# A change to a kernel

A Trainium2 kernel in Tile. Each change is traced through the code before it is run; then its result is given, and at the end why.

## The inputs

From the reference program:

~~~python
D_MODEL = 1024
BATCH = 1
SEQ = 2048
DEPTH = 1
CONV_WIDTH = D_MODEL // 2
CONV_K = 3
RWKV_WIDTH = D_MODEL - CONV_WIDTH
HEAD_SIZE = 64
RWKV_HEADS = RWKV_WIDTH // HEAD_SIZE
D_DECAY_LORA = 64
D_AAA_LORA = 64
D_GATE_LORA = 128
D_FF = -(-8 * D_MODEL // (3 * 256)) * 256
N_MOD = 6
DEEPNORM_ALPHA = (2.0 * DEPTH) ** 0.25
DEEPNORM_BETA = (8.0 * DEPTH) ** -0.25
LN_EPS = 1e-5
GN_EPS = 64e-5
N_CONV_COLS = 3 * CONV_WIDTH
N_SHIFT_COLS = 3 * RWKV_WIDTH + D_DECAY_LORA + D_AAA_LORA + D_GATE_LORA
N_IN_COLS = N_CONV_COLS + N_SHIFT_COLS
kernel_name = "hymba_conv_rwkv7_deepnorm_adaln"
_drawn_inputs = setup_inputs
def setup_inputs(seed: int = 0) -> dict:
    key = jax.random.key(seed)
    ks = jax.random.split(key, 24)
    def nrm(k, shape, scale):
        return jax.random.normal(k, shape, jnp.float32) * scale
    L, D = DEPTH, D_MODEL
    return {
        "x": nrm(ks[0], (BATCH, SEQ, D), 1.0),
        "c": nrm(ks[1], (BATCH, D), 1.0),
        "w_mod": nrm(ks[2], (L, D, N_MOD * D), 0.1 * D ** -0.5),
        "b_mod": nrm(ks[3], (L, N_MOD * D), 0.02),
        "w_in": nrm(ks[4], (L, D, N_IN_COLS), D ** -0.5),
        "conv_w": nrm(ks[5], (L, CONV_K, CONV_WIDTH), CONV_K ** -0.5),
        "mu_shift": jax.random.uniform(ks[6], (L, N_SHIFT_COLS), jnp.float32),
        "w0": jax.random.uniform(ks[7], (L, RWKV_WIDTH), jnp.float32, -5.0, -1.0),
        "w_decay_up": nrm(ks[8], (L, D_DECAY_LORA, RWKV_WIDTH), 0.1 * D_DECAY_LORA ** -0.5),
        "a0": nrm(ks[9], (L, RWKV_WIDTH), 0.1),
        "a_up": nrm(ks[10], (L, D_AAA_LORA, RWKV_WIDTH), 0.1 * D_AAA_LORA ** -0.5),
        "g_up": nrm(ks[11], (L, D_GATE_LORA, RWKV_WIDTH), D_GATE_LORA ** -0.5),
        "k_k": 0.85 + nrm(ks[12], (L, RWKV_WIDTH), 0.02),
        "k_a": 1.0 + nrm(ks[13], (L, RWKV_WIDTH), 0.02),
        "r_k": nrm(ks[14], (L, RWKV_HEADS, HEAD_SIZE), 0.1),
        "lnx_g": 1.0 + nrm(ks[15], (L, RWKV_WIDTH), 0.02),
        "lnx_b": nrm(ks[16], (L, RWKV_WIDTH), 0.02),
        "w_out": nrm(ks[17], (L, D, D), DEEPNORM_BETA * D ** -0.5),
        "ln1_g": 1.0 + nrm(ks[18], (L, D), 0.02),
        "ln1_b": nrm(ks[19], (L, D), 0.02),
        "w_ffn_in": nrm(ks[20], (L, D, 2 * D_FF), D ** -0.5),
        "w_ffn_out": nrm(ks[21], (L, D_FF, D), DEEPNORM_BETA * D_FF ** -0.5),
        "ln2_g": 1.0 + nrm(ks[22], (L, D), 0.02),
        "ln2_b": nrm(ks[23], (L, D), 0.02),
    }
def setup_inputs(seed=0):
    import zlib
    import numpy as np
    out = dict(_drawn_inputs(seed))
    spreads = {}
    factors = {'w_decay_up': 8.0,
     'a0': 7.069,
     'a_up': 7.212,
     'k_k': 32.986,
     'k_a': 8.0,
     'lnx_g': 23.344,
     'lnx_b': 24.348,
     'ln1_g': 2.793,
     'ln1_b': 2.72,
     'ln2_g': 7.95,
     'ln2_b': 8.219}
    for name, (base, spread) in spreads.items():
        noise = np.random.default_rng([zlib.crc32(name.encode()), seed]).standard_normal(out[name].shape)
        drawn = base * np.exp(spread * noise) if base else spread * noise
        out[name] = __import__('jax').numpy.asarray(drawn.astype(out[name].dtype))
    for name, factor in factors.items():
        out[name] = (out[name] * factor).astype(out[name].dtype)
    return out
~~~

## The kernel

This version passes the check below. Parts that the changes do not touch are left out, as marked.

~~~python
import collections
import functools
import itertools
import math
from contextlib import ExitStack, contextmanager
import concourse.bass as bass
import concourse.tile as tile
from concourse import mybir
from concourse._compat import with_exitstack
F32 = mybir.dt.float32
F32R = mybir.dt.float32r
AF = mybir.ActivationFunctionType
ALU = mybir.AluOpType
AX = mybir.AxisListType
PSUM = bass.MemoryType.PSUM
DRAM = bass.MemoryType.DRAM
P = 128
D = 1024
KT = D // P
S = 2048
DFF = 2816
FT = DFF // P
FK = FT // 2
FFS = [k + h * FK for k in range(FK) for h in range(2)]
NQ = 4
QT = S // NQ
C = 64
NC_Q = QT // C
NHP = 4
HB = 16
HT = 1024
MMB, RBB = 3, 2
ORDER = (
# ... lines 34 to 38 left out
PE_K = (8, 2, 2, 2, 2, 2, 2, 2)
WARM = 13
AT = 8
AHEAD = 3
LAST, LAST2, AHEAD3 = 6, 2, 2
D_M = 2.3
D_M0 = 0.0
D_N, D_H = 9.0, 2.7
D_SS, D_B, D_SC, D_EV, D_W, D_CH, D_PT, D_G = 2.09, 7.34, 4.73, 1.5, 2.2, 1.3, 12.0, 3.34
D_ST, D_NS, D_TR, D_GH = 1.1, 13.0, 2.0, 15.0
D_RB = 3.0
MM = 0.216
ALPHA = 2.0 ** 0.25
LN_EPS = 1e-5
GN_EPS = 64e-5
KAPPA = 0.5 * math.exp(-0.5)
V_W0, V_A0, V_KK, V_KA, V_RK, V_LG, V_LB = 0, 4, 8, 12, 16, 20, 24
V_MU = 28
V_CW = 42
V_LN1G, V_LN1B = 54, 62
V_BMOD = 70
NV = 118
K_ID, K_BLK, K_STRICT, K_INCL, K_ID64, K_RST = 0, 128, 256, 320, 384, 512
NK = 1024
HEADS = slice(0, 64), slice(64, 128)
class Interleave:
    def __init__(self):
        self.now, self.tasks, self.banks = 0.0, [], [0.0] * RBB
    def free(self, n=1):
        return lambda: sorted(self.banks)[n - 1] <= self.now
    def take(self, n=1, lag=None):
        self.banks = sorted(sorted(self.banks)[n:] + [self.now + (D_RB if lag is None else lag)] * n)
    def spawn(self, task, lasting=False):
        self.tasks.append([self.now, None, task, lasting])
    def side(self):
        for t in self.tasks:
            if t[0] <= self.now and (t[1] is None or t[1]()):
                try:
                    cost, wait, *cond = next(t[2])
                except StopIteration:
                    self.tasks.remove(t)
                    return True
                self.now += cost
                t[0], t[1] = self.now + wait, cond[0] if cond else None
                return True
        return False
    def __call__(self, stream, last=True):
        more = True
        while more or any(last or not t[3] for t in self.tasks):
            if self.side():
                continue
            cost = next(stream, 0) if more else None
            if cost == 0:
                more = False
            elif cost is not None:
                self.now += cost
            elif self.tasks and not self.side():
                self.now = min(t for t in [t[0] for t in self.tasks] + self.banks if t > self.now)
class Pools:
    def __init__(self, first, second, early):
        self.pools, self.early = (second, first), early
    def tile(self, shape, dtype, name, tag=None, bufs=1):
        return self.pools[(tag or name) in self.early].tile(shape, dtype, tag=tag or name, name=name, bufs=bufs)
# ... lines 102 to 124 left out
):
# ... lines 126 to 128 left out
    const = ctx.enter_context(tc.tile_pool(name="const", bufs=1))
    dram = ctx.enter_context(tc.tile_pool(name="dram", bufs=1, space=DRAM))
    psum = ctx.enter_context(tc.tile_pool(name="psum", bufs=1, space=PSUM))
    yT = dram.tile([KT, P, S], F32, name="yT")
    h2d = dram.tile([KT, P, S], F32, name="h2d")
    xhd = dram.tile([S, D], F32, name="xhd")
    gtd = dram.tile([D], F32, name="gtd")
    wfs = dram.tile([FT, P, D], F32, name="wfs")
    fd = dram.tile([S // HT, 7, FK, P, 512], F32, name="fd")
    vecs = const.tile([P, NV], F32, name="vecs")
    load(out=vecs, in_=vec)
    cs = const.tile([P, KT], F32, name="cs")
    load(out=cs, in_=cT)
    kst = const.tile([P, NK], F32, name="kst")
    ident = kst[:, K_ID:K_ID + P]
    blk = kst[:, K_BLK:K_BLK + P]
    strict, incl, id64 = (kst[:, k:k + C].unsqueeze(1).to_broadcast([P, NC_Q, C])
                          for k in (K_STRICT, K_INCL, K_ID64))
    rst = kst[:, K_RST:K_RST + QT]
    ones = const.tile([P, P], F32, name="ones")
    dve.memset(ones, 1.0)
    nhalf = const.tile([P, 16], F32, name="nhalf")
    dve.memset(nhalf, -0.5)
    pmod = const.tile([P, 40], F32, name="pmod")
    sh1, sc1p, gt1p, sh2, sc2 = (pmod[:, 8 * i:8 * i + 8] for i in range(5))
    s_c = const.tile([P, KT], F32, name="s_c")
    th_c = const.tile([P, KT], F32, name="th_c")
# ... lines 156 to 159 left out
    def behind(*engines):
        with ExitStack() as stack:
            for eng in engines:
                stack.enter_context(tc.issue_after(next(
                    i for i in reversed(nc.cur_bb.bb.instructions) if i.engine == eng.engine)))
            yield
    def mm_tile(name):
        return psum.tile([P, 512], F32, tag="mm", name=name, bufs=MMB)
    def mod_sums(macc):
        def fetch(j, kt, n):
            w = lnp.tile([P, 512], F32, tag="xr", name=f"wm{j}_{kt}_{n}", bufs=2)
            load(out=w, in_=wmod2[j, kt, :, n * 512:(n + 1) * 512])
            return w
# ... lines 173 to 175 left out
        for (j, kt, n), then in zip(pieces, pieces[1:] + [None]):
            acc, sk, w0 = macc[:, j, n * 512:(n + 1) * 512], s_c[:, kt:kt + 1], w
            w = then and fetch(*then)
            if kt == 0:
                act.activation(acc, w0, AF.Identity, scale=sk)
# ... lines 181 to 184 left out
    def mod_cols(j, acc):
        ps = mm_tile(f"psm{j}")
        for n in range(KT):
            pe.matmul(ps[:, n:n + 1], acc[:, n * P:(n + 1) * P], ones[:, 0:1], start=True, stop=True)
        dve.tensor_tensor(out=pmod[:, j * 8:j * 8 + 8], in0=ps[:, :KT],
                          in1=vecs[:, V_BMOD + j * 8:V_BMOD + j * 8 + 8], op=ALU.add)
    def mod_row(acc, bpool):
        for n in range(2):
            ns = slice(n * 512, (n + 1) * 512)
            ps = mm_tile(f"psm5_{n}")
            pe.matmul(ps, ones, acc[:, ns], start=True, stop=True)
            br = bpool.tile([1, 512], F32, tag="cg", name=f"br{n}", bufs=1)
            load(out=br, in_=rows[4, ns].unsqueeze(0))
            dve.scalar_tensor_tensor(out=br, in0=ps[0:1, :], scalar=1.0, in1=br, op0=ALU.add, op1=ALU.add)
            load(out=gtd[ns].unsqueeze(0), in_=br)
    def split(hi, lo, raw, lo_eng=None):
        act.copy(out=hi, in_=raw)
        (lo_eng or pool).tensor_sub(lo, raw, hi)
    def mm3(ps, lh, ll, rh, rl, start, stop):
        pe.matmul(ps, lh, rh, start=start, stop=False)
        pe.matmul(ps, lh, rl, start=False, stop=False)
        pe.matmul(ps, ll, rh, start=False, stop=stop)
    wp = ctx.enter_context(tc.tile_pool(name="wp", bufs=1))
    hp_ = ctx.enter_context(tc.tile_pool(name="hp", bufs=1))
    lnp = ctx.enter_context(tc.tile_pool(name="lnp", bufs=1))
    done = set()
    s2 = const.tile([P, 8], F32, name="s2")
    b2 = const.tile([P, 8], F32, name="b2")
    def f512(tag, name, bufs, dt=F32):
        return wp.tile([P, 512], dt, tag=tag, name=name, bufs=bufs)
    def half_weight(src, name):
        raw = f512("raw", "r" + name, 3)
        load(out=raw, in_=src)
        wh = f512("wh", "h" + name, 4, F32R)
        wl = f512("wl", "l" + name, 4, F32R)
        split(wh, wl, raw, dve)
        return wh, wl
    def dense(mov, *tiles):
        pss = [mm_tile("d" + name) for _, name in tiles]
        for h in range(2):
            ws = [half_weight(w[:, 4 * h:4 * h + 4, :].rearrange("p k c -> p (k c)"), f"{name}_{h}")
                  for w, name in tiles]
            for k in range(4):
                kk, ks = 4 * h + k, slice(k * P, (k + 1) * P)
                for ps, (wh, wl) in zip(pss, ws):
                    for i, (l, r) in enumerate(((wh, mov[kk][0]), (wh, mov[kk][1]), (wl, mov[kk][0]))):
                        pe.matmul(ps, l[:, ks], r, start=kk == 0 and i == 0, stop=kk == KT - 1 and i == 2)
                        yield MM
        return pss
    def hpair(name):
        return [hp_.tile([P, QT], F32R, tag="hT", name=name + x, bufs=HB) for x in "hl"]
    def temp(name):
        return hp_.tile([P, 512], F32, tag="hT", name=name, bufs=HB)
    def norm_stats(z, u):
        st = lnp.tile([P, 2, 6], F32, tag="st", name="st" + u, bufs=5)
        for n in range(2):
            dve.bn_stats(out=st[:, n, :], in_=z[:, n * 512:(n + 1) * 512])
        return norm_scale(st, u)
    def norm_scale(st, u):
        mv = lnp.tile([P, 2], F32, tag="mv", name="mv" + u, bufs=2)
        dve.bn_aggr(out=mv, in_=st)
        rs = lnp.tile([P, 2], F32, tag="rs", name="rs" + u, bufs=2)
        pool.tensor_scalar(rs[:, 0:1], mv[:, 1:2], LN_EPS, None, ALU.add)
        pool.tensor_tensor(out=rs[:, 0:1], in0=rs[:, 0:1], in1=nhalf[:, 0:1], op=ALU.pow)
        dve.scalar_tensor_tensor(out=rs[:, 1:2], in0=mv[:, 0:1], scalar=-1.0, in1=rs[:, 0:1],
                                 op0=ALU.mult, op1=ALU.mult)
        return rs
    def fetch_y(q):
        buf = lnp.tile([P, 4, D], F32, tag="xz", name=f"yz{q}", bufs=1)
        raws = [buf[:, k // 2, k % 2 * 512:(k % 2 + 1) * 512] for k in range(KT)]
        for k, raw in enumerate(raws):
            load(out=raw, in_=yT[k, :, q * QT:(q + 1) * QT])
        return raws
    def out_proj(q, spawn, raws=None):
        qs = slice(q * QT, (q + 1) * QT)
        ys = []
        for k in range(KT):
            if raws:
                raw = raws[k]
            else:
                raw = lnp.tile([P, QT], F32, tag="xr", name=f"yr{q}_{k}", bufs=2)
# ... lines 266 to 269 left out
        def add(n, mt):
            yield 0, 2.0, run.free()
            run.take()
            pst = psum.tile([P, 4, P], F32, tag="rb", bufs=RBB, name=f"mtt{q}_{n}")
            for a in range(4):
                pe.transpose(pst[:, a, :], mt[:, a * P:(a + 1) * P], ident)
            xs = xz[:, :, n * P:(n + 1) * P]
            dve.scalar_tensor_tensor(out=xs, in0=xs, scalar=ALPHA, in1=pst, op0=ALU.mult, op1=ALU.add)
            yield 0.45, 0
        def norm():
            yield 0, 3.0
            for a in range(4):
                z = xz[:, a, :]
                rs = norm_stats(z, f"a{q}_{a}")
                act.activation(z, z, AF.Identity, scale=rs[:, 0:1], bias=rs[:, 1:2])
                t0 = q * QT + a * P
                load(out=xhd[t0:t0 + P, :], in_=z)
            yield 0, D_N
            hb = lnp.tile([P, KT, P], F32, tag="hb", name=f"hb{q}", bufs=1)
            for a in range(4):
                z = xz[:, a, :]
                t0 = q * QT + a * P
                for n in range(2):
                    yield 0, 0, run.free()
                    run.take(1, D_H + 1)
                    ps = psum.tile([P, 4, P], F32, tag="rb", bufs=RBB, name=f"ht{q}_{a}_{n}")
# ... lines 296 to 306 left out
        for ns in ((0, 1), (2,), (3,), (4,), (5,), (6, 7)):
            pss = yield from dense(ys, *((wout[n], f"o{q}_{n}") for n in ns))
            if ns[0] == 0:
                while q and ("norm", q - 1) not in done:
                    yield None
                xz = lnp.tile([P, 4, D], F32, tag="xz", name=f"xz{q}", bufs=1)
                load(out=xz, in_=x[qs, :].rearrange("(a p) d -> p a d", p=P))
            for n, ps in zip(ns, pss):
                mt = lnp.tile([P, QT], F32, tag="mt", name=f"mt{q}_{n}", bufs=1)
                act.activation(mt, ps, AF.Identity, scale=gt1p[:, n:n + 1])
                spawn(add(n, mt))
        spawn(norm(), True)
    with ExitStack() as ph1:
        rw = Pools(ph1.enter_context(tc.tile_pool(name="rw", bufs=1)),
                   ph1.enter_context(tc.tile_pool(name="rwb", bufs=1, side="right")), EARLY1)
        dsc = ph1.enter_context(tc.tile_pool(name="dsc", bufs=1, space=DRAM))
        omu = rw.tile([P, 14], F32, name="omu")
        dve.tensor_scalar(omu, vecs[:, V_MU:V_MU + 14], -1.0, 1.0, ALU.mult, ALU.add)
        mu = vecs[:, V_MU:V_MU + 14]
        hvec = rw.tile([P, 40], F32, name="hvec")
# ... lines 327 to 337 left out
        uph = rw.tile([P, 512], F32R, name="uph")
        upl = rw.tile([P, 512], F32R, name="upl")
        gu = rw.tile([P, 512], F32, name="gu")
        blkr = rw.tile([P, P], F32R, name="blkr")
        carry = rw.tile([P, 2, 14], F32, name="carry")
        dve.memset(carry, 0.0)
        zcar = rw.tile([P, 4, 2], F32, name="zcar")
        dve.memset(zcar, 0.0)
        Sst = [rw.tile([P, C], F32, name=f"Sst{i}") for i in range(NHP)]
        for i in range(NHP):
            pool.memset(Sst[i], 0.0)
        Gfs = [rw.tile([P, NC_Q, C], F32, name=f"Gf{i}") for i in range(2)]
        Gds = [dsc.tile([8, NC_Q, 16, 16], F32, name=f"Gd{i}") for i in range(2)]
        H16s = [rw.tile([P, NC_Q, C], F32, name=f"H16{i}") for i in range(1)]
        for t in H16s:
            pool.memset(t, 0.0)
        def late_loads():
            load(out=kst, in_=cst)
            raw = f512("raw", "upraw", 3)
            load(out=raw, in_=wup)
            split(uph, upl, raw)
            load(out=gu, in_=gup)
            act.copy(out=blkr, in_=blk)
        def t2k(tag, name, bufs=1, dt=F32):
            return rw.tile([P, QT], dt, tag=tag, name=name, bufs=bufs)
        def shifted(q, ps, i, o):
            a = t2k("A", "A", 1)
            act.activation(a, ps, AF.Identity, scale=omu[:, i:i + 1])
            m = mu[:, i:i + 1]
            dve.scalar_tensor_tensor(out=o[:, 1:QT], in0=ps[:, 0:QT - 1], scalar=m, in1=a[:, 1:QT],
                                     op0=ALU.mult, op1=ALU.add)
            dve.scalar_tensor_tensor(out=o[:, 0:1], in0=carry[:, q % 2, i:i + 1], scalar=m, in1=a[:, 0:1],
                                     op0=ALU.mult, op1=ALU.add)
            act.copy(out=carry[:, 1 - q % 2, i:i + 1], in_=ps[:, QT - 1:QT])
        def c3(ap):
            return ap.rearrange("p (c t) -> p c t", t=C)
        def unit(n, q, hp, r, kx, vx, lo):
# ... lines 375 to 377 left out
            def until(what, i):
                return lambda: i < 0 or (what, i) in done
            def each(f):
                for c in range(NC_Q):
                    for h in range(2):
                        f(c, h, heads[h], heads[1 - h])
            def rb(name, shape=(NC_Q, C)):
                return psum.tile([P, *shape], F32, tag="rb", bufs=RBB, name=name + u)
            cols = slice(hp * P, (hp + 1) * P)
            psz = mm_tile("z" + u)
            psa = psum.tile([P, 512], F32, tag="rb", bufs=RBB, name="a" + u)
# ... lines 389 to 410 left out
            pss = psum.tile([P, NC_Q], F32, tag="rb", bufs=RBB, name="ss" + u)
            each(lambda c, h, hr, kr: pe.matmul(pss[hr, c:c + 1], sq[hr, c * C:(c + 1) * C], ones[hr, 0:1],
                                                start=True, stop=True))
            rn2 = rw.tile([P, NC_Q], F32, tag="rn2", name="rn2" + u, bufs=3)
# ... lines 415 to 419 left out
            BK = rw.tile([P, NC_Q, 2 * C], F32, tag="BK", name="BK" + u, bufs=1)
# ... lines 421 to 431 left out
            Pc = rw.tile([P, NC_Q, C + 1], F32, tag="Pc", name="Pc" + u, bufs=2)
            pool.memset(Pc[:, :, 0:1], 1.0)
            act.activation(Pc[:, :, 1:C + 1], c3(cum), AF.Exp, scale=-KAPPA)
            Ak = rw.tile([P, NC_Q, C], F32, tag="Ak", name="Ak" + u, bufs=1)
            dve.scalar_tensor_tensor(out=Ak, in0=c3(kx), scalar=nkk[:, hp:hp + 1], in1=Pc[:, :, 0:C],
                                     op0=ALU.mult, op1=ALU.mult)
            R = rw.tile([P, NC_Q, C], F32, tag="R", name="R" + u, bufs=2)
            dve.tensor_tensor(out=R, in0=c3(r), in1=Pc[:, :, 1:C + 1], op=ALU.mult)
            VU = rw.tile([P, NC_Q, 2, C], F32, tag="VU", name="VU" + u, bufs=2)
# ... lines 441 to 443 left out
            for h, kr in enumerate(reversed(heads)):
                act.copy(out=VU[kr, :, h, :], in_=ps[kr])
            psb = mm_tile("b" + u)
            pe.matmul(psb, blkr, rkh, start=True, stop=False)
# ... lines 448 to 456 left out
            Np = rw.tile([P, NC_Q, C], F32, tag="Np", name="Np" + u, bufs=2)
            with behind(dve):
                dve.tensor_tensor(out=Np, in0=ps, in1=rn2.unsqueeze(2).to_broadcast([P, NC_Q, C]), op=ALU.mult)
            yield 1.15, D_ST, run.free()
            run.take()
            AV = rw.tile([P, NC_Q, 2, C], F32, tag="AV", name="AV" + u, bufs=2)
            ps1 = rb("at")
            each(lambda c, h, hr, kr: pe.matmul(ps1[hr, c, :], Ak[hr, c, :], ident[hr, hr], start=True, stop=True))
            act.copy(out=AV[:, :, 0, :], in_=ps1)
            yield 1.15, D_ST, run.free()
            run.take()
            ps2 = rb("sk")
            each(lambda c, h, hr, kr: pe.matmul(ps2[kr, c, :], BK[hr, c, first[1 - h]], Ak[hr, c, :],
                                                start=True, stop=True))
            AK = rw.tile([P, NC_Q, C], F32, tag="AK", name="AK" + u, bufs=1)
            dve.tensor_tensor(out=AK, in0=ps2, in1=strict, op=ALU.mult)
            yield 1.15, D_ST
            BT = []
            for c4 in range(2):
                yield 0, 0, run.free()
                run.take()
                t = rw.tile([P, 4, 2 * C], F32, tag="BT", name=f"BT{u}_{c4}", bufs=4)
                ps3 = rb(f"bt{c4}", (4, P))
                for ci in range(4):
                    pe.transpose(ps3[:, ci, :], BK[:, 4 * c4 + ci, :], ident)
                act.copy(out=t, in_=ps3)
                BT.append(t)
                yield 0.45, D_ST
            yield 0, 0, run.free(2)
            run.take(2, 4.5)
# ... lines 487 to 489 left out
            for h in range(2):
                t = rw.tile([P, NC_Q, C], F32, tag="Ym", name=f"Ym{u}_{h}", bufs=4)
                dve.tensor_tensor(out=t, in0=ps4[h], in1=incl, op=ALU.mult)
                Ym.append(t)
            done.add(("bk", n))
            yield 2.3, D_ST, run.free()
            run.take()
            ps5 = rb("x")
            each(lambda c, h, hr, kr: pe.matmul(ps5[hr, c, :], AK[kr, c, :], VU[kr, c, h, :], start=True, stop=True))
            act.copy(out=AV[:, :, 1, :], in_=ps5)
            done.add(("bt", n))
            yield 1.15, 0, until("solve", n - 1)
            H16, Gf, Gd = H16s[0], Gfs[hp % 2], Gds[hp % 2]
            Nd = dsc.tile([8, NC_Q, 16, 16], F32, tag="Nd", name="Nd" + u, bufs=2)
# ... lines 504 to 506 left out
            Ns = rw.tile([P, 256], F32, tag="Ns", name="Ns" + u, bufs=1)
            load(out=Ns, in_=Nd.rearrange("b c s t -> (b c) (s t)").unsqueeze(0).to_broadcast([2, 64, 256]))
            Nv = Ns.rearrange("p (s t) -> p s t", t=16)
            G = rw.tile([P, 8, 16], F32, tag="G", name="G" + u, bufs=1)
            load(out=G.rearrange("p j t -> p (j t)"), in_=ginit)
            pr = rw.tile([P, 512], F32, tag="pr", name="pr" + u, bufs=2)
            yield 0, D_NS
            with behind(dve):
                dve.memset(Ns[:, 0:256:17], 1.0)
            for t in range(1, 16):
                if t % 3 == 1:
                    yield 0, D_TR
                with behind(dve):
                    v = pr[:, :8 * (t + 1)].rearrange("p (j k) -> p j k", k=t + 1)
# ... lines 521 to 524 left out
            for b in range(8):
                load(out=H16[16 * b:16 * b + 16, :, b % 4 * 16:b % 4 * 16 + 16],
                     in_=Gd[b].rearrange("c j t -> j c t"))
            yield 0, D_GH
            LT = rw.tile([P, NC_Q, C], F32, tag="pr", name="LT" + u, bufs=2)
            with behind(dve, act):
                dve.transpose(out=LT.rearrange("p c t -> p (c t)"), in_=H16.rearrange("p c t -> p (c t)"))
                act.copy(out=Gf, in_=H16)
            yield 0, 1.5
            psz = psum.tile([P, NC_Q, C], F32, tag="sv", name="pz" + u, bufs=1)
# ... lines 535 to 537 left out
            Z = rw.tile([P, NC_Q, C], F32, tag="pr", name="Z" + u, bufs=2)
            act.copy(out=Z, in_=psz)
            yield 1.15, 1.6
            psd = psum.tile([P, NC_Q, C], F32, tag="sv", name="pd" + u, bufs=1)
# ... lines 542 to 544 left out
            for b in range(4):
                at = slice(32 * b, 32 * b + 16), slice(0, NC_Q), slice(b % 2 * 32 + 16, b % 2 * 32 + 32)
                act.copy(out=Gf[at], in_=psd[at])
            GT = rw.tile([P, NC_Q, 32], F32, tag="G", name="GT" + u, bufs=1)
            dve.transpose(out=GT, in_=Gf[:, :, 0:32])
            yield 1.15, 3.0
            Q = rw.tile([P, NC_Q, 32], F32, tag="pr", name="Q" + u, bufs=2)
            psq = psum.tile([P, NC_Q, 32], F32, tag="sv", name="pq" + u, bufs=1)
# ... lines 553 to 557 left out
            for h in range(2):
                p0 = h * 64
                act.copy(out=Q[p0 + 32:p0 + 64], in_=psq[p0 + 32:p0 + 64])
            yield 0.65, 1.8
            psg = psum.tile([P, NC_Q, 32], F32, tag="sv", name="pg" + u, bufs=1)
# ... lines 563 to 573 left out
            WT = rw.tile([P, NC_Q, C], F32, tag="WT", name="WT" + u, bufs=1)
# ... lines 575 to 593 left out
            MT = rw.tile([P, NC_Q, C], F32, tag="MT", name="MT" + u, bufs=1)
# ... lines 595 to 601 left out
            S = rw.tile([P, NC_Q, C], F32, tag="S", name="S" + u, bufs=1)
            act.copy(out=S[:, 0, :], in_=Sst[hp])
            psS = psum.tile([P, NC_Q, C], F32, tag="ch", name="s" + u, bufs=1)
# ... lines 605 to 607 left out
            psY = psum.tile([P, NC_Q, C], F32, tag="y", name="y" + u, bufs=1)
# ... lines 609 to 622 left out
            ms = rw.tile([P, NC_Q], F32, tag="ms", name="ms" + u, bufs=2)
            dve.tensor_reduce(out=ms, in_=y8, axis=AX.X, op=ALU.add)
            pool.tensor_scalar(ms, ms, -1.0 / C, None, ALU.mult)
            yc = rw.tile([P, NC_Q, C], F32, tag="yc", name="yc" + u, bufs=1)
            dve.tensor_tensor(out=yc, in0=y8, in1=ms.unsqueeze(2).to_broadcast([P, NC_Q, C]), op=ALU.add)
            ysq = rw.tile([P, NC_Q, C], F32, tag="yo", name="ysq" + u, bufs=1)
            act.activation(ysq, yc, AF.Square)
            vs = rw.tile([P, NC_Q], F32, tag="vs", name="vs" + u, bufs=2)
# ... lines 631 to 635 left out
            psT = psum.tile([P, NC_Q, C], F32, tag="y", name="pt" + u, bufs=1)
# ... lines 637 to 642 left out
            psG = psum.tile([P, 512], F32, tag="y", name="g" + u, bufs=1)
# ... lines 644 to 649 left out
        def conv(q, g, hT, got):
# ... lines 651 to 654 left out
            z = rw.tile([P, QT + 2], F32, tag="z", name=f"z{q}_{g}", bufs=1)
# ... lines 656 to 666 left out
        class Inputs:
            def __init__(self, q):
                self.q, self.got = q, []
            def __getitem__(self, k):
                while len(self.got) <= k:
                    self.make(len(self.got))
                return self.got[k]
            def make(self, k):
                q = self.q
                xr = lnp.tile([P, QT], F32, tag="xr", name=f"xr{q}_{k}", bufs=2)
                load(out=xr, in_=xT[k, :, q * QT:(q + 1) * QT])
                hh, hl = hpair(f"h{q}_{k}")
                act.activation(hh, xr, AF.Identity, scale=sc1p[:, k:k + 1], bias=sh1[:, k:k + 1])
                dve.tensor_scalar(xr, xr, sc1p[:, k:k + 1], sh1[:, k:k + 1], ALU.mult, ALU.add)
                dve.tensor_sub(hl, xr, hh)
                self.got.append((hh, hl))
        def start(hT):
            tiles = (24, 25, 12, 16, 20)
            pss = [psum.tile([P, 512], F32, tag=tag, name=f"d0_{i}", bufs=bufs)
                   for i, (tag, bufs) in zip(tiles, (("mm", MMB),) * 3 + (("rb", RBB),) * 2)]
            macc = lnp.tile([P, 4, D], F32, tag="xz", name="macc0", bufs=1)
            w_slots = [macc[:, 1 + i, :] for i in range(3)]
            w_slots += [rw.tile([P, KT * P], F32, tag="AV", name=f"wm0_ax{i}", bufs=2) for i in range(2)]
            yms = [[rw.tile([P, 512], F32, tag="Ym", name=f"wm0_ym{i}{j}", bufs=4) for j in range(2)] for i in range(2)]
            w_slots += [rw.tile([P, KT * P], F32, tag="BK", name="wm0_BK", bufs=1)]
            yms += [[rw.tile([P, 512], F32, tag=tag, name=f"wm0_{tag}", bufs=1) for tag in ("WT", "MT")]]
            w_slots = [(w[:, 0:512], w[:, 512:1024]) for w in w_slots] + yms
            w_slots = [[temp(f"wm0_{i}_{j}") for j in range(2)] for i in range(4)] + w_slots + w_slots[:3]
            r_slots = [lnp.tile([P, D], F32, tag="hb", name="r0_hb", bufs=1)]
            r_slots += [rw.tile([P, D], F32, tag="VU", name=f"r0_VU{i}", bufs=2) for i in range(2)]
# ... lines 697 to 700 left out
            b1p = rw.tile([P, KT], F32, tag="rn2", name="b1p", bufs=3)
            dve.tensor_scalar(b1p, vecs[:, V_BMOD + KT:V_BMOD + 2 * KT], 1.0, None, ALU.add)
            mods, xs, raws, ws, accs = [], [], {}, {}, {}
            def fetch(n):
                mods.append(w_slots[2 * n:2 * n + 2])
                for j, w in enumerate(mods[n]):
                    for i in range(2):
                        load(out=w[i], in_=wmod1[1 - j, n, :, i * 512:(i + 1) * 512])
                xr = t2k(("tz", "Pi", "ta", "nb", "sq", "yo", "yc", "cg")[n], f"xr0_{n}")
                load(out=xr, in_=xT[n, :, 0:QT])
                xs.append(xr)
            def fetch_w(i, h):
                raws[i, h] = next(r_slots)
                load(out=raws[i, h], in_=win[i][:, 4 * h:4 * h + 4, :].rearrange("p k c -> p (k c)"))
            def weight(i, h):
                if i >= 24:
                    ws[i, h] = [f512("w" + x, f"{x}0_{i}_{h}", 4, F32R) for x in "hl"]
                else:
                    ws[i, h] = [rw.tile([P, 512], F32R, tag=tag, name=f"{x}0_{i}_{h}", bufs=bufs)
                                for x, (tag, bufs) in zip("hl", itertools.islice(p_slots, 2))]
                split(*ws[i, h], raws[i, h])
            def sums(n):
                for j, kn in ((1, KT), (0, KT - PE_K[n])):
                    if kn:
                        acc = accs[n, j] = (macc[:, 0, n * P:(n + 1) * P] if j else
                                            rw.tile([P, P], F32, tag="G", name=f"acc{n}", bufs=1))
                        for kt in range(kn):
                            wk, sk = mods[n][1 - j][kt // 4][:, kt % 4 * P:(kt % 4 + 1) * P], s_c[:, kt:kt + 1]
                            if kt == 0:
                                dve.tensor_scalar(acc, wk, sk, None, ALU.mult)
                            else:
                                dve.scalar_tensor_tensor(out=acc, in0=wk, scalar=sk, in1=acc, op0=ALU.mult, op1=ALU.add)
            def operand(n):
                ps = psum.tile([P, 512], F32, tag=("sv", "ch", "y")[n % 3], name=f"psm0_{n}", bufs=1)
# ... lines 735 to 767 left out
            for k in range(KT):
# ... lines 769 to 778 left out
                for at, (n, m) in enumerate(passes):
                    if at == AT and k + 1 < KT:
                        operand(k + 1)
                        for i in late:
                            weight(i, 1)
                    w, r = ws[tiles[n], h][m // 2], hT[k][m % 2]
                    pe.matmul(pss[n], w[:, ks], r, start=k == 0 and m == 0, stop=k == KT - 1 and m == 1)
                    yield MM
            late_loads()
            return pss
        def low_rank(q, ps, ps2):
            t1 = t2k("r", f"lr{q}")
            shifted(q, ps, 12, t1)
            act.activation(t1[0:64], t1[0:64], AF.Tanh)
            th = t2k("th", f"th{q}", 1, F32R)
            tl = t2k("tl", f"tl{q}", 1, F32R)
            split(th, tl, t1, dve)
            sg = t2k("sg", f"sg{q}", 2)
            shifted(q, ps2, 13, sg)
            act.activation(sg, sg, AF.Tanh, scale=0.5)
            dve.tensor_scalar(sg, sg, 0.5, 0.5, ALU.mult, ALU.add)
            return th, tl, sg
        def rkv(q, hp, hT, lo, got):
            n = NHP * q + hp
            u = f"{q}_{hp}"
            ps = got.pop(0) if got else (yield from dense(hT, (win[12 + hp], f"{q}_{12 + hp}")))[0]
            r = t2k("r", "r" + u)
            shifted(q, ps, hp, r)
            ps = got.pop(0) if got else (yield from dense(hT, (win[16 + hp], f"{q}_{16 + hp}")))[0]
            kx = t2k("k", "k" + u)
            shifted(q, ps, 4 + hp, kx)
            ps = got.pop(0) if got else (yield from dense(hT, (win[20 + hp], f"{q}_{20 + hp}")))[0]
            vx = t2k("v", "v" + u)
            shifted(q, ps, 8 + hp, vx)
            spawn(unit(n, q, hp, r, kx, vx, lo))
        def finish_mod(macc):
            for j in (2, 3, 4):
                mod_cols(j, macc[:, j - 2, :])
            mod_row(macc[:, 3, :], rw)
            dve.tensor_scalar(gt1p, gt1p, 1.0, None, ALU.add)
            dve.scalar_tensor_tensor(out=s2, in0=sc2, scalar=1.0, in1=vecs[:, V_LN1G:V_LN1G + 8],
                                     op0=ALU.add, op1=ALU.mult)
            dve.scalar_tensor_tensor(out=b2, in0=sc2, scalar=1.0, in1=vecs[:, V_LN1B:V_LN1B + 8],
                                     op0=ALU.add, op1=ALU.mult)
            dve.tensor_tensor(out=b2, in0=b2, in1=sh2, op=ALU.add)
            yield 2.5
        def stream():
            for q in range(NQ):
                hT = Inputs(q) if q else []
                got = yield from (dense(hT, (win[24], f"{q}_24"), (win[25], f"{q}_25")) if q else start(hT))
                lo = low_rank(q, got.pop(0), got.pop(0))
                if q == 0:
                    macc = lnp.tile([P, 4, D], F32, tag="xz", name="macc1", bufs=1)
                    sums = mod_sums(macc)
                    spawn(sums)
                todo = list(ORDER[q])
                while todo:
                    at = 0
                    while todo[at][0] == "u" and not ready(NHP * q + int(todo[at][1])):
                        at = next((j for j, x in enumerate(todo) if x[0] in "co" and "f0" not in todo[:j]), None)
                        if at is None:
                            yield None
                            at = 0
                    kind, i = todo.pop(at)
                    i = int(i)
                    if kind == "u":
                        yield from rkv(q, i, hT, lo, got)
                    elif kind == "c":
                        yield from conv(q, i, hT, got)
                    elif kind == "f":
                        for _ in sums:
                            pass
                        yield from finish_mod(macc)
                    else:
                        yield from out_proj(i, spawn)
        def ready(n):
            return n == 0 or ("prep", n - 1) in done
        with tc.manual_schedule(engines={mybir.EngineType.PE}):
            run = Interleave()
            spawn = run.spawn
            run(stream(), False)
    PRODS = (
        (3, ("11",), ("12", "-22")),
# ... lines 862 to 868 left out
    def plus_minus(out, blocks, terms, eng=None):
        a, b = terms
        (eng or dve).tensor_tensor(out=out, in0=blocks[a], in1=blocks[b.lstrip("-")],
                                   op=ALU.subtract if b[0] == "-" else ALU.add)
    def combine(blocks, terms, hi, lo, out, lo_eng):
        if len(terms) == 1:
            t = blocks[terms[0]]
        else:
            t = out()
            plus_minus(t, blocks, terms)
        split(hi, lo, t, lo_eng)
        return hi, lo
    def gather(c, i, ps, t, u, temp=temp):
        def add(b, in0, in1, op=ALU.add):
            if (b, t) not in c:
                c[b, t] = temp(f"c{b}{u}")
            dve.tensor_tensor(out=c[b, t], in0=in0, in1=in1, op=op)
        if i in (3, 4):
            b = "22" if i == 3 else "21"
            c[b, t] = temp(f"c{b}{u}")
            act.copy(out=c[b, t], in_=ps)
        if i == 5:
            add("12", ps, c["22", t])
        elif i == 1:
            add("22", ps, c["22", t])
            add("11", c["22", t], c["12", t], ALU.subtract)
        elif i in (4, 7):
            add("11", ps, c["11", t])
        elif i == 2:
            add("21", ps, c["21", t])
            add("22", c["22", t], ps, ALU.subtract)
        elif i == 6:
            add("22", ps, c["22", t])
    banks = itertools.cycle((("mm", MMB), ("rb", RBB), ("ch", 1), ("mm", MMB), ("rb", RBB), ("sv", 1),
                             ("mm", MMB), ("y", 1)))
    def bank(name):
        tag, bufs = next(banks)
        return psum.tile([P, 512], F32, tag=tag, name=name, bufs=bufs)
    with ExitStack() as ph2:
        fa = Pools(ph2.enter_context(tc.tile_pool(name="fa", bufs=1, reuse_waits="tile")),
                   ph2.enter_context(tc.tile_pool(name="fab", bufs=1, reuse_waits="tile", side="right")), EARLY2)
        U = {}
        def cycle(*makers):
            it = itertools.cycle(makers)
            return lambda: next(it)()
        def moving(half):
            def operand(i, k, terms, raws, n):
                hi, lo = [fa.tile([P, 512], F32R, tag=f"h2{i}", name=f"u{x}{half}_{i}_{k}", bufs=8) for x in "hl"]
                U[half, i, k] = combine(raws, terms, hi, lo, sums, (dve, pool)[n % 2])
            def fetch(t, name, k):
                kk, n = 4 * (int(name[0]) - 1) + k, int(name[1]) - 1
                t0 = half * HT + n * 512
                load(out=t, in_=h2d[kk, :, t0:t0 + 512])
                return t
            def own():
                return fa.tile([P, 512], F32, tag="us", name=f"us{half}", bufs=1)
            names = ("12", "22", "11", "21")
            hb = lnp.tile([P, 2, 512], F32, tag="hb", name=f"bh{half}", bufs=1)
            if half == 0:
                sums = cycle(lambda: hb[:, 0, :], lambda: hb[:, 1, :], own)
                for prods in (PRODS[:2], PRODS[2:4], PRODS[4:]):
                    for k in range(4):
                        raws = {}
                        for b in names:
                            if any(b in (x.lstrip("-") for x in terms) for _, _, terms in prods):
                                t = (lnp.tile([P, 512], F32, tag="xr", name=f"b{k}_{b}", bufs=2) if b == "21" else
                                     fa.tile([P, 512], F32, tag="rawx", name=f"b{k}_{b}", bufs=4))
                                raws[b] = fetch(t, b, k)
                        for n, (i, _, terms) in enumerate(prods):
                            operand(i, k, terms, raws, n + k)
                return
            xz = lnp.tile([P, 4, D], F32, tag="xz", name="bz", bufs=1)
            slots = [xz[:, i // 2, i % 2 * 512:(i % 2 + 1) * 512] for i in range(8)] + [hb[:, 0, :], hb[:, 1, :]]
            slots += [lnp.tile([P, 512], F32, tag="xr", name=f"bx{i}", bufs=2) for i in range(2)]
            slots += [temp(f"bt{i}") for i in range(4)]
            sums = cycle(lambda: temp("us"), own)
            raws = {k: {} for k in range(4)}
            for b in names:
                for k in range(4):
                    raws[k][b] = fetch(slots.pop(0), b, k)
            yield
            for i, _, terms in PRODS:
                for k in range(4):
                    operand(i, k, terms, raws[k], k)
                yield
        def weights():
            for half in range(S // HT):
                for ff in FFS:
                    u = f"{half}_{ff}"
                    raws = {}
                    for b in ("11", "12", "22", "21"):
                        raws[b] = (f512("raw", f"w{u}_{b}", 3) if b[0] == "1" else
                                   fa.tile([P, 512], F32, tag="rawx", name=f"w{u}_{b}", bufs=4))
                        h = int(b[1]) - 1
                        load(out=raws[b],
                             in_=wfi[(int(b[0]) - 1) * FT + ff][:, 4 * h:4 * h + 4, :].rearrange("p k c -> p (k c)"))
                    for i, terms, _ in PRODS:
                        yield combine(raws, terms, f512("wh", f"wh{u}_{i}", 4, F32R), f512("wl", f"wl{u}_{i}", 4, F32R),
                                      lambda: temp(f"ws{u}_{i}"), pool)
        def ffn_in():
            yield from out_proj(NQ - 2, run.spawn)
            for _ in moving(0):
                pass
            todo = weights()
            got = list(itertools.islice(todo, AHEAD))
            for half in range(S // HT):
                F = {}
                for n_ff, ff in enumerate(FFS):
                    between = half == 0 and n_ff == 3
                    u = f"{half}_{ff}"
                    M, c = {}, {}
                    after = moving(half + 1) if ff == FFS[-1] and half + 1 < S // HT else iter(())
                    next(after, None)
                    if between:
                        while ("norm", NQ - 2) not in done:
                            yield None
                        raws = fetch_y(NQ - 1)
                    for n, (i, _, _) in enumerate(PRODS):
                        if not between or n < 7 - AHEAD:
                            got += itertools.islice(todo, 1)
                        wh, wl = got.pop(0)
                        M[i] = bank(f"f{u}_{i}")
                        for k in range(4):
                            ks = slice(k * P, (k + 1) * P)
                            mm3(M[i], wh[:, ks], wl[:, ks], *U[half, i, k], k == 0, k == 3)
                            yield 3 * MM
                        next(after, None)
                        gather(c, i, M[i], 0, u)
                        if half and n_ff > 3 and (7 * n_ff + n) % 2:
                            next(scaled, None)
                    if half and ff == FFS[2]:
                        late_rows()
                        scaled = scale_weights()
                    if half and ff == FFS[-1]:
                        got3.extend(itertools.islice(todo3, AHEAD3))
                    for n in range(HT // 512):
                        g, up = c[f"1{n + 1}", 0], c[f"2{n + 1}", 0]
                        th = temp(f"th{u}_{n}")
                        act.activation(th, g, AF.Tanh, scale=0.5)
                        dve.scalar_tensor_tensor(out=th, in0=th, scalar=1.0, in1=g, op0=ALU.add, op1=ALU.mult)
                        dve.scalar_tensor_tensor(out=th, in0=th, scalar=0.5, in1=up, op0=ALU.mult, op1=ALU.mult)
                        F[f"{n + 1}{1 + ff // FK}"] = th
                    if ff >= FK:
                        k = ff - FK
                        for i, terms, _ in PRODS:
                            if len(terms) == 1:
                                t = F[terms[0]]
                            else:
                                t = temp(f"fs{half}_{i}_{k}")
                                plus_minus(t, F, terms)
                            load(out=fd[half, i - 1, k], in_=t)
                    if between:
                        yield from out_proj(NQ - 1, run.spawn, raws)
                        got += itertools.islice(todo, AHEAD)
        rw3 = []
        def scale_weights():
            for ff in range(FT):
                for m in range(2):
                    ms = slice(m * 512, (m + 1) * 512)
                    w = lnp.tile([P, 512], F32, tag="xr", name=f"wf{ff}_{m}", bufs=2)
                    load(out=w, in_=wfo[ff, :, ms])
                    dve.tensor_tensor(out=w, in0=w, in1=rw3[0][:, ms], op=ALU.mult)
                    load(out=wfs[ff, :, ms], in_=w)
                    yield
        def late_rows():
            rws = lnp.tile([P, 4, D], F32, tag="xz", name="rws", bufs=1)
            b2r = lnp.tile([P, D], F32, tag="hb", name="b2r", bufs=1)
            rw3.extend([rws[:, i, :] for i in range(4)] + [b2r])
            load(out=rws[:, 0, :], in_=gtd.partition_broadcast(P))
            for i in range(4):
                load(out=rw3[1 + i], in_=rows[i].partition_broadcast(P))
            pool.tensor_scalar(rws[:, 1:3, :], rws[:, 1:3, :], ALPHA, None, ALU.mult)
        def residuals():
            for n, (b, half, t) in enumerate((b, half, t) for b in ("12", "11", "22", "21") for half in range(2)
                                             for t in range(4)):
                t0, ms = half * HT + (int(b[0]) - 1) * 512 + t * P, slice((int(b[1]) - 1) * 512, int(b[1]) * 512)
                r = fa.tile([P, 512], F32, tag=("h22", "h26")[n % 2], name=f"r{half}_{b}_{t}", bufs=8)
                load(out=r, in_=xhd[t0:t0 + P, ms])
                dve.tensor_tensor(out=r, in0=r, in1=rw3[1][:, ms], op=ALU.mult)
                dve.tensor_tensor(out=r, in0=r, in1=rw3[2][:, ms], op=ALU.add)
                rs_made.append(r)
                yield
        stats = {}
        rs_made, rs_todo = collections.deque(), residuals()
        def added(half, b, t):
            dve.tensor_tensor(out=c[half][b, t], in0=c[half][b, t], in1=rs_made.popleft(), op=ALU.add)
            next(rs_todo, None)
        def stat(c, half, b, t):
            if (half, b[0], t) not in stats:
                at = K_RST + 12 * (8 * int(b[0]) - 8 + 4 * half + t)
                stats[half, b[0], t] = kst[:, at:at + 12].rearrange("p (m s) -> p m s", s=6)
            dve.bn_stats(out=stats[half, b[0], t][:, int(b[1]) - 1, :], in_=c[b, t])
        def norm(c, half, a, t):
            t0 = half * HT + (int(a) - 1) * 512 + t * P
            rs = norm_scale(stats[half, a, t], f"b{half}_{a}_{t}")
            for m in range(2):
                ms = slice(m * 512, (m + 1) * 512)
                z = c.pop((f"{a}{m + 1}", t))
                act.activation(z, z, AF.Identity, scale=rs[:, 0:1], bias=rs[:, 1:2])
                dve.tensor_tensor(out=z, in0=z, in1=rw3[3][:, ms], op=ALU.mult)
                dve.tensor_tensor(out=z, in0=z, in1=rw3[4][:, ms], op=ALU.add)
                load(out=out[0, t0:t0 + P, ms], in_=z)
# ... lines 1071 to 1073 left out
        def f_loads():
            for halves, p, k in steps:
                i = PRODS[p][0]
                for half in halves:
                    f = fa.tile([P, 512], F32, tag="rawx", name=f"fr{half}_{i}_{k}", bufs=4)
                    load(out=f, in_=fd[half, i - 1, k])
                    yield f
        def w_loads():
            for halves, p, k in steps:
                if halves[0]:
                    return
                blocks = {}
                for b in (b.lstrip("-") for b in PRODS[p][2]):
                    blocks[b] = fa.tile([P, 512], F32, tag="h25", name=f"w{p}_{b}_{k}", bufs=8)
                    ms = slice((int(b[1]) - 1) * 512, int(b[1]) * 512)
                    load(out=blocks[b], in_=wfs[FK * (int(b[0]) - 1) + k, :, ms])
                yield blocks
        def operands():
            fs, ws, blocks, kept = f_loads(), w_loads(), [], []
            got = list(itertools.islice(fs, 2))
            for n, (halves, p, k) in enumerate(steps):
                i, _, terms = PRODS[p]
                F = {}
                for half in halves:
                    got += itertools.islice(fs, 1)
                    F[half] = [fa.tile([P, 512], F32R, tag=("h23", "h21")[n % 2], name=f"f{x}{half}_{i}_{k}", bufs=8)
# ... lines 1100 to 1106 left out
                if len(terms) == 2:
                    t = (lnp.tile([P, 512], F32, tag="mt", name="ws" + u, bufs=1) if k % 2 else
                         fa.tile([P, 512], F32, tag="us", name="ws" + u, bufs=1))
                if p == 6 and k < 8:
                    wh, wl = (fa.tile([P, 512], F32R, tag=tag, name=f"o{x}{u}", bufs=8)
# ... lines 1112 to 1122 left out
        c, M, later, held = ({}, {}), {}, collections.deque(), []
        def after(half, i, t):
            then = {
                1: ((added, half, "12", t), (stat, c[half], half, "12", t)),
                4: ((added, half, "21", t),),
                7: ((stat, c[half], half, "11", t), (norm, c[half], half, "1", t)),
                2: ((stat, c[half], half, "21", t),),
                6: ((stat, c[half], half, "22", t), (norm, c[half], half, "2", t)),
            }.get(i, ())
            return [functools.partial(*f) for f in then]
        tags = itertools.cycle(("h24", "h27"))
        def extra(name):
            return fa.tile([P, 512], F32, tag=next(tags), name=name, bufs=8)
        def do_later(n):
            for _ in range(n):
                for f in (later.popleft() if later else ()):
                    f()
        with tc.manual_schedule(engines={mybir.EngineType.PE}):
            for n, (halves, p, k) in enumerate(steps):
                got3 += itertools.islice(todo3, 1)
                i = PRODS[p][0]
                if k == 0:
                    for half in halves:
                        banks3 = (("rb", RBB), ("sv", 1), ("mm", MMB), ("y", 1)), (("mm", MMB), ("rb", RBB), ("ch", 1), ("mm", MMB))
                        M[half] = [psum.tile([P, 512], F32, tag=tag, name=f"o{half}_{i}_{t}", bufs=bufs)
                                   for t, (tag, bufs) in enumerate(banks3[half])]
                if p < 3 and n % 2:
                    next(rs_todo)
                do_later(2 if len(later) > 8 else 1)
# ... lines 1152 to 1154 left out
                for half in halves:
                    for t in range(4):
                        ts = slice(t * P, (t + 1) * P)
                        for m, (F, wh, wl) in enumerate(held):
                            fh, fl = F[half]
                            mm3(M[half][t], fh[:, ts], fl[:, ts], wh, wl, k == 0, k == FK - 1 and m == len(held) - 1)
                        if k == FK - 1:
                            gather(c[half], i, M[half][t], t, f"{half}_{t}",
# ... lines 1163 to 1167 left out
                held.clear()
                if k == FK - 1 and i == 1:
                    later.extend([functools.partial(added, half, b, t)] for b in ("11", "22") for half in halves
                                 for t in range(4))
def _arrays(inp):
    import numpy as np
    def c(a):
        return np.ascontiguousarray(a)
# ... lines 1176 to 1216 left out
_OUTS = [((1, S, D), "float32")]
def kernel(**inputs):
# ... lines 1219 to 1225 left out
    for name, a in _arrays(inputs).items():
        arrays[f"in_{name}_dram"] = a
        args.append(nc.dram_tensor(f"in_{name}_dram", a.shape, _mybir.dt.from_np(a.dtype), kind="ExternalInput").ap())
    for i, (shape, dtype) in enumerate(_OUTS):
        dt = _mybir.dt.from_np(_np.dtype(dtype))
        args.append(nc.dram_tensor(f"out_{i}_dram", shape, dt, kind="ExternalOutput").ap())
# ... lines 1232 to 1237 left out
~~~

## The check

Each version is built for the chip and then run in the instruction-level simulator with its race detector on. The run must end, and the outputs must be finite and agree with the reference within bounds. A version can fail by a data race, a semaphore race, a deadlock, NaN or inf, wrong values, a read of memory that it has not written, or a refusal by the build. The simulator fills memory that was never written with NaN and refuses most reads of bytes that still belong to an earlier tile. Tile gives a tile its slot at its first write; tiles of one tag take their slots in the order in which the code first writes them, while other ready work may be reordered; a deadlock over slots is found when the kernel is built. The race detector takes semaphore waits and drains, with what follows from them, as order. Queue order serves between TensorE's matmuls and transposes, except in the row-tile case below; on another engine it does not order a compute instruction's write after an earlier compute instruction's read, whatever the distance. It also counts as data races, when nothing orders them, two engines on one PSUM bank and 32-partition quadrant, reads included; two matmuls from different row tiles of one tiling mode into one bank and quadrant; and two Pool instructions in which different Q7 cores both read or both write the same 16 partitions, the cores being counted from each operand's start partition. A wait on an engine's compute instruction covers its earlier compute instructions. Most reads of SBUF or PSUM bytes last written under another tensor's name are refused, padding included.

## Change 1, to the kernel above

~~~diff
--- before.py
+++ after.py
@@ -966,7 +966,14 @@
                         yield combine(raws, terms, f512("wh", f"wh{u}_{i}", 4, F32R), f512("wl", f"wl{u}_{i}", 4, F32R),
                                       lambda: temp(f"ws{u}_{i}"), pool)
         def ffn_in():
-            yield from out_proj(NQ - 2, run.spawn)
+            def part(stream, n):
+                for cost in stream:
+                    yield cost
+                    n -= cost is not None
+                    if not n:
+                        return
+            proj = out_proj(NQ - 2, run.spawn)
+            yield from part(proj, 5 * 3 * KT)
             for _ in moving(0):
                 pass
             todo = weights()
@@ -994,6 +1001,8 @@
                             yield 3 * MM
                         next(after, None)
                         gather(c, i, M[i], 0, u)
+                        if not half and not n_ff and not n:
+                            yield from proj
                         if half and n_ff > 3 and (7 * n_ff + n) % 2:
                             next(scaled, None)
                     if half and ff == FFS[2]:
~~~

### Trace

1. Hunk 1 wraps the start of `ffn_in`: `proj = out_proj(NQ - 2, run.spawn)` is now advanced by `part` for `5 * 3 * KT` = 120 costs, then left suspended while `moving(0)`, `weights()` and the AHEAD fetch are written. Hunk 2 resumes it with `yield from proj` after the first product of half 0 (`n_ff` 0, `n` 0). No shape or semaphore changes. The order of first writes moves for tags "mm", "wh", "wl", "raw" and "rb".

2. Where does `part` stop? `dense` yields 2 halves x 4 k x 3 = 24 times per tile. The groups (0,1), (2,), (3,), (4,) give 48, 72, 96, 120. `n -= cost is not None` does not count the None yields of the norm wait. The stop is therefore at the last matmul of column tile 4, before its `act.activation(mt, ps, ...)`. Tile 5 and the pair (6, 7) remain. The count is exact, and no matmul is lost or repeated.

3. Do PSUM banks "mm" (3) jam? At the pause, o2_4 is held unread. `bank` gives the first product an "mm" tile, which can take the slot of an earlier column tile whose activation is already written. On resumption, o2_4's activation is written at once, o2_5 takes another freed slot, and (6, 7) need two. Product 0's bank is read by `act.copy(out=c[b, t], in_=ps)` in `gather` for i = 3. By bank count alone nothing is stuck.

4. Does `moving(0)` read data not yet made? It fetches `h2d` for `t0 = half * HT + n * 512`, tokens 0 to 1023, which are quarters 0 and 1. `while q and ("norm", q - 1) not in done` has passed inside `proj` before its first `xz`, so norm 1 is done. Quarter 2 is not read here, and `fetch_y` still waits for `("norm", NQ - 2)`. This closes.

5. How many "wh" slots are live at resumption? `f512("wh", ..., 4, F32R)` gives four, and "wl" four, shared by `half_weight` and `weights`. `got = list(itertools.islice(todo, AHEAD))` makes three pairs. At `n` = 0 `between` is false, so `got += itertools.islice(todo, 1)` makes a fourth, and `got.pop(0)` uses the first. After product 0, three pairs in `got` stay live. Their readers are the `mm3` calls of products 1 to 3, all written after `yield from proj`.

6. Tile 5 through the remaining slot: `half_weight` for h = 0 takes product 0's slot, its 12 matmuls follow, and h = 1 is created only after them, so one free slot serves in turn. The slot count allows this group.

7. The pair (6, 7): `ws = [half_weight(...) for w, name in tiles]` makes two "wh" tiles before any matmul of that half. One takes the single free slot. The second finds three slots held by `got` and one by o2_6. Can o2_6's slot free first? No: `for ps, (wh, wl) in zip(pss, ws)` alternates the two tiles for each k, so o2_6's k = 1 matmuls come after o2_7's k = 0 matmuls, which need o2_7's weights.

8. Can the scheduler run products 1 to 3 earlier to free slots? The phase-1 and final PE loops are printed under `tc.manual_schedule(engines={mybir.EngineType.PE})`; the wrapper around `ffn_in` lies in omitted lines. Even if PE could be reordered, step 9 offers a second obstacle. With PE in written order the need is 3 + 2 = 5 slots of 4, a closed cycle. The other `out_proj` call avoids it: `if not between or n < 7 - AHEAD` stops refilling so that `got` is empty before `yield from out_proj(NQ - 1, run.spawn, raws)`.

9. A second look at "hT" (HB = 16). `dense(ys, ...)` needs high and low parts for all 8 k until column 7; their allocation lies in omitted `out_proj` lines, but 8 `hpair`s would fill all 16 slots. `combine` in `weights` calls `temp(f"ws{u}_{i}")`, also tag "hT", for two-term weights. If `ys` lives there, that temporary waits for proj's end, its "wh" write waits on it, and o2_5's "wh" comes after that write in tag order. That would be a cycle even before the pair. It rests partly on unseen lines.

10. Are values or unwritten reads in question? `part` preserves generator state, and every operand has its writer under its own name. No race appears, since Tile derives the semaphores.

11. Forecast: the "wh"/"wl" over-subscription is counted from printed lines, and "hT" probably closes a cycle sooner. Both are slot cycles found when the kernel is built, ahead of any numerical result.

Verdict before the run: it deadlocks (chance of passing: 3 in 100).

### Result

The version deadlocked.

~~~text
DeadlockException: Deadlock detected!
Tile yz3_15815 (needed by I-15816, InstDMACopy from kernel.py::256) is waiting for a slot of tag 'xz' of pool 'lnp' (bufs=1); all of that tag's slots are held by xz2_14673.
Tile ws0_0_5_15043 (needed by I-15044, InstTensorTensor from kernel.py::871) is waiting for a slot of tag 'hT' of pool 'hp' (bufs=16); all of that tag's slots are held by y2_0h_14553, y2_0l_14554, y2_1h_14559, y2_1l_14560, y2_2h_14565, y2_2l_14566, y2_3h_14571, y2_3l_14572, y2_4h_14577, y2_4l_14578, y2_5h_14583, y2_5l_14584, y2_6h_14589, y2_6l_14590, y2_7h_14595, y2_7l_14596.
Tile ro2_5_1_15099 (needed by I-15100, InstDMACopy from kernel.py::217) is waiting for a slot of tag 'raw' of pool 'wp' (bufs=3); all of that tag's slots are held by ro2_5_0_15075, w0_0_11_15029, w0_0_12_15031.
Tile w0_1_22_15538 (needed by I-15539, InstDMACopy from kernel.py::963) is waiting for a slot of tag 'rawx' of pool 'fa' (bufs=4); all of that tag's slots are held by w0_0_21_15035, w0_0_22_15033, w0_11_21_15330, w0_11_22_15328.
If the tiles on a line above must be live at the same time, raise bufs= for their tag or give some of them another tag.
  line 1241, in kernel: with _tile.TileContext(nc, schedule_with_timeline_sim=True) as tc:
~~~

## Trying a fix

Step 9 found it: ws0_0_5_15043 is the "hT" temporary, and y2_0h to y2_7l are the 16 holders. ro2_5_1_15099 waits behind it on "raw". Step 7's "wh" shortage needs mending too, and perhaps the "hT" tile in product 0's `gather`.

~~~diff
--- before.py
+++ after.py
@@ -978,5 +978,5 @@
                 pass
             todo = weights()
-            got = list(itertools.islice(todo, AHEAD))
+            got = list(itertools.islice(todo, 1))
             for half in range(S // HT):
                 F = {}
@@ -992,5 +992,5 @@
                         raws = fetch_y(NQ - 1)
                     for n, (i, _, _) in enumerate(PRODS):
-                        if not between or n < 7 - AHEAD:
+                        if (half or n_ff or n) and (not between or n < 7 - AHEAD):
                             got += itertools.islice(todo, 1)
                         wh, wl = got.pop(0)
@@ -1001,7 +1001,8 @@
                             yield 3 * MM
                         next(after, None)
-                        gather(c, i, M[i], 0, u)
                         if not half and not n_ff and not n:
                             yield from proj
+                            got += itertools.islice(todo, AHEAD)
+                        gather(c, i, M[i], 0, u)
                         if half and n_ff > 3 and (7 * n_ff + n) % 2:
                             next(scaled, None)
~~~

Only the one-term weight of product 0 now precedes the resumed projection, so no "hT" tile is wanted and all four "wh" slots serve tiles 5 to 7. One "raw" slot remains, enough in turn. The new risk is "mm": the first product's bank stays held, leaving two for columns 6 and 7, which needs columns 4 and 5 evacuated through the single "mt" slot. The `add` tasks should be interleaved in time. Chance of passing: 83 in 100.

The patched version passed the check.

The run confirms that the three hunks together cure the fault; the patched version was not run on a chip. `moving(0)` and product 0's matmuls keep their place ahead of `yield from proj`; given up is preparing products 5, 1 and 4's weights, and reading product 0's bank, before it. The moved `gather` was not tested alone, so its need is unproven. Resuming `proj` just before product 0 was another place, which was not run.

## Why change 1 failed

The rule is Tile's slot order: tiles of one tag are first written in code order, and a slot frees only after its tile's last use, here its last reader. A paused generator's operands stay live, so nothing that its own end needs may stand behind a tile waiting for their slots. Before the change, `yield from out_proj(NQ - 2, run.spawn)` wrote those last readers ahead of every weight temporary.

On a chip. The build stops while the instructions are being ordered, so no program exists and nothing reaches a chip.

The trace in hindsight. Step 9 decided it. It rested partly on left-out `out_proj` lines; the message settles that by naming the holders of "hT".

Step 6 is false in "The slot count allows this group". It counted "wh" alone; column 5 is where the build stuck, its "wh" tile queued behind product 5's, which is filled from a temporary with no "hT" slot.

Step 7's 3 + 2 = 5 "wh" tiles against 4 recounts correctly, but the message names no "wh" tile and the build stuck before the pair, so that fault was never run by itself. The patched version avoids it too: one weight pair is made before the resumption, and product 0 has used it by then. Step 2's 48, 72, 96, 120 and step 3's bank count hold.

To carry over. When a generator is suspended and other tile-allocating code is written in the gap, count each shared tag with the paused code's live tiles included, temporaries too. Then check whether a blocked tile, or one filled from it, stands ahead, in its tag's order, of a tile that the paused code needs to finish.
